# Hybrid layer step: gated convolution, recurrent attention, merge, norms, embedding gate

A Trainium2 kernel in Tile, and a series of changes to it. Each change is traced through the code, then its result is given.

The kernel walks three token blocks from `plan()`, and for each one runs `path_b` over eight heads, `path_a`, a merge, an output product, two norms and a final gate. Weight products run on TensorE as three matmuls over `hi` and `lo` parts of float32 operands, and many are seven-product block schemes listed in `PRODUCTS` and `IN_TURN`. Activations live in one ring of `RING` equal slots with tag `r`, half-width temporaries in tag `hf`, weights in pool `wp`, and sums in eight PSUM banks split between `psg` and `psa`; rows that are needed later are spilled to DRAM tiles. Work of one phase is placed among the matmuls of another through the `hooks` list, which `path_b` and `spread_out` fill and `hook()` empties. Tracked tile accesses order writers and readers, and a tile takes its slot at its first write.

## The inputs

The reference program's inputs, by name, type and shape:

~~~text
x_prompt: float32 [1, 2048, 1024]
x_sample: float32 [1, 64, 1024]
state_conv: float32 [1, 1, 2, 1024]
state_hgrn: float32 [1, 1, 8, 128, 128]
p_prompt: float32 [1, 1, 2048, 256]
p_sample: float32 [1, 1, 64, 256]
w_in: float32 [1, 1024, 10240]
conv_w: float32 [1, 3, 1024]
lb_raw: float32 [2, 1024]
g_pre: float32 [1, 1024]
g_onorm: float32 [1, 1024]
w_a_out: float32 [1, 1024, 1024]
w_b_out: float32 [1, 1024, 1024]
w_o: float32 [1, 1024, 1024]
g_post: float32 [1, 1024]
g_ple: float32 [1, 1024]
w_ple_gate: float32 [1, 1024, 1024]
w_ple_proj: float32 [1, 256, 1024]
~~~

## The kernel

This version passes the check below. Parts that the changes do not touch are left out, as marked.

~~~python
from contextlib import ExitStack, contextmanager, nullcontext
from functools import partial
from itertools import zip_longest
import concourse.bass as bass
import concourse.tile as tile
from concourse import mybir
from concourse.masks import make_identity
from concourse._compat import with_exitstack
F32 = mybir.dt.float32
F32R = mybir.dt.float32r
I32 = mybir.dt.int32
AF = mybir.ActivationFunctionType
ALU = mybir.AluOpType
PSUM = bass.MemoryType.PSUM
DRAM = bass.MemoryType.DRAM
P = 128
D = 1024
KB = D // P
KH = KB // 2
NH = 8
CH = 64
SEQ = 2048
DEC = 64
TOK = SEQ + DEC
PLE = 256
EPS = 1e-6
QK_SCALE = 128 ** -0.5
VA, BA, CA, ZA, QQ, FF, IV, ZB, GA, GB = range(10)
W_A, W_B, W_O, W_G = 80, 88, 96, 104
SIZES = (704, 704, 704)
CUT = SIZES[0] + SIZES[1] - DEC
BMAX = max(SIZES)
HMAX = 384
RING = 51
HALVES = 9
LEAD = 7
def plan():
    out, t0 = [], 0
    for n in SIZES:
        runs, groups = [], []
        for lo, hi, sample in ((0, CUT, False), (CUT, CUT + DEC, True), (CUT + DEC, TOK, False)):
            a, b = max(lo, t0) - t0, min(hi, t0 + n) - t0
            if a < b:
                runs.append((a, b - a, sample))
                for o in range(a, b, 2 * CH):
                    groups.append(dict(off=o, len=min(2 * CH, b - o), sample=sample, first=t0 + o == 0, end=o + 2 * CH >= b))
        npair = sum(g["len"] == 2 * CH for g in groups)
        assert all(g["len"] == 2 * CH for g in groups[:npair])
        parts = [groups[i : min(i + 4, npair)] for i in range(0, npair, 4)] + [[g] for g in groups[npair:]]
        halves = [dict(t0=t0 + o, off=o, n=n // 2) for o in (0, n // 2)]
        out.append(dict(t0=t0, n=n, runs=runs, npair=npair, parts=parts, groups=groups, segs=halves, last=t0 + n == TOK))
        t0 += n
    return out
PRODUCTS = (
    ("a", "A11", "B11", True, False),
    ("c", "S3", "T3", True, False),
    ("d", "S1", "T1", True, False),
    ("b", "S2", "T2", True, True),
    ("a", "A12", "B21", False, True),
    ("c", "A22", "T4", False, True),
    ("d", "S4", "B22", False, True),
)
IN_TURN = (("A11", "B11"), ("A12", "B21"), ("S2", "T2"), ("S3", "T3"), ("A22", "T4"), ("S1", "T1"), ("S4", "B22"))
@with_exitstack
def hybrid_step(
# ... lines 66 to 74 left out
    s0: bass.AP,
    y_fm: bass.AP,
    conv_p: bass.AP,
    conv_s: bass.AP,
    hgrn_p: bass.AP,
    hgrn_s: bass.AP,
):
    nc = tc.nc
    V, A, G, T, SP = nc.vector, nc.scalar, nc.gpsimd, nc.tensor, nc.sync
    blocks = plan()
    NPART = max(len(b["parts"]) for b in blocks)
    const = ctx.enter_context(tc.tile_pool(name="const", bufs=1))
    wp = ctx.enter_context(tc.tile_pool(name="wp", bufs=4))
    ring = ctx.enter_context(tc.tile_pool(name="ring", bufs=RING))
    small = ctx.enter_context(tc.tile_pool(name="small", bufs=4))
    dram = ctx.enter_context(tc.tile_pool(name="dram", bufs=1, space=DRAM))
    psg = ctx.enter_context(tc.tile_pool(name="psg", bufs=5, space=PSUM))
    psa = ctx.enter_context(tc.tile_pool(name="psa", bufs=3, space=PSUM))
    uid = [0]
    def nm(s):
        uid[0] += 1
        return f"{s}_{uid[0]}"
    wide = [blocks[0]["n"]]
    @contextmanager
    def width_of(bl):
        before, wide[0] = wide[0], bl["n"]
        try:
            yield
        finally:
            wide[0] = before
    def of_block(bl, gen):
        while True:
            with width_of(bl):
                try:
                    next(gen)
                except StopIteration:
                    return
            yield
    def rt(n=None, dt=F32):
        return ring.tile([P, BMAX + 4], dt, tag="r", name=nm("r"))[:, : n or wide[0]]
    def hf(n=None):
        return ring.tile([P, HMAX], F32, tag="hf", name=nm("hf"), bufs=HALVES)[:, : n or wide[0] // 2]
    def ps_attn():
        return psa.tile([P, 512], F32, tag="pa", name=nm("pa"))
    def ps_gemm():
        return psg.tile([P, 512], F32, tag="pg", name=nm("pg"))[:, : wide[0] // 2]
    def spill(kind, j):
        return dram.tile([P, BMAX], F32, tag=f"{kind}{j}", name=nm(kind), bufs=2)[:, : wide[0]]
    ident = const.tile([P, P], F32, tag="ident", name="ident")
    make_identity(nc, ident)
    mhalf = const.tile([P, 1], F32, tag="mhalf", name="mhalf")
    V.memset(mhalf, -0.5)
    vec = const.tile([P, 9, KB], F32, tag="vec", name="vec")
    g_pre, g_on, g_post, g_ple = (vec[:, i, :] for i in range(4))
    cw = [vec[:, 4 + i, :] for i in range(3)]
    caus = const.tile([P, 2, P], I32, tag="caus", name="caus")
    keep = const.tile([P, BMAX], F32, tag="keep", name="keep")
    atts = [
        const.tile([P, max(len(b["parts"][i]) for b in blocks if i < len(b["parts"])), P], F32, tag=f"att{i}", name=f"att{i}") for i in range(NPART)
    ]
    lbt = const.tile([P, 4, KB], F32, tag="lbt", name="lbt")
    lb, omlb, nomlb, tmp = (lbt[:, i, :] for i in range(4))
    lb0, lb1 = vec[:, 7, :], vec[:, 8, :]
    hist_p = const.tile([P, KB, 2], F32, tag="histp", name="hist_p")
    V.memset(hist_p, 0.0)
    hist_s = const.tile([P, KB, 2], F32, tag="hists", name="hist_s")
    states = [None] * NH
    lone = [const.tile([P, 1, P], F32, tag=f"lone{i}", name=f"lone{i}") for i in range(3)]
    def constants():
# ... lines 144 to 163 left out
        V.reciprocal(tmp, tmp)
        V.tensor_tensor(lb, lb, tmp, ALU.mult)
        V.tensor_scalar(omlb, lb, -1.0, 1.0, ALU.mult, ALU.add)
        V.tensor_scalar(nomlb, lb, 1.0, -1.0, ALU.mult, ALU.add)
    def split(src, hi, lo):
        return A.copy(hi, src).ins, V.tensor_tensor(lo, src, hi.bitcast(F32), ALU.subtract).ins
    def split_rt(src):
        hi, lo = (rt(src.shape[-1], F32R) for _ in range(2))
        split(src, hi, lo)
        return hi, lo
    def load_raw(src):
        raw = wp.tile([P, 4, P], F32, tag="raw", name=nm("raw"), bufs=5)
        SP.dma_start(raw, src)
        return raw
    lows, turn = {}, [0]
    def low_tile():
        turn[0] += 1
        if turn[0] % 7 in (1, 3, 5):
            return sum_tile(F32R)
        return wp.tile([P, 4, P], F32R, tag="lo", name=nm("lo"))
    def sum_tile(dt=F32):
        return wp.tile([P, 4, P], dt, tag="s", name=nm("s"), bufs=3)
    def split_w(raw, key=None, queue=SP):
        hi = wp.tile([P, 4, P], F32R, tag="hi", name=nm("hi"), bufs=5)
        if key in lows:
            lo = low_tile()
            A.copy(hi, raw)
            SP.dma_start(lo.bitcast(F32), lows[key])
            return hi, lo
        lo = wp.tile([P, 4, P], F32R, tag="lo", name=nm("lo"))
        split(raw, hi, lo)
        if key is not None:
            lows[key] = dram.tile([P, 4, P], F32, tag=f"lo{key}", name=nm("low"), bufs=1)
            queue.dma_start(lows[key], lo.bitcast(F32))
        return hi, lo
    def load_w(idx, anew=False):
        parts = []
        for half_ in range(2):
            raw = load_raw(w_blk[idx, half_])
            with tc.high_priority():
                unread = W_A <= idx < W_O and (idx % KB < KH or half_ == 0)
                parts.append(split_w(raw, None if anew or unread else (idx, half_)))
        return parts
    last, hooks, copies, adds = [None], [], [None], [None]
    def placed():
        return tc.issue_after(last[0]) if last[0] is not None else nullcontext()
    def paced(dma):
        tc.add_manual_dep(
            dma.ins, last[0].name, mybir.DependencyInfo(mybir.DependencyClass.Sync, mybir.DependencyReason.DATA), reason="paced"
        )
    def behind_all(marks):
        order = ExitStack()
        for ins in marks:
            order.enter_context(tc.issue_after(ins))
        return order
    def hook():
        if hooks:
            step = hooks.pop(0)
            if step is not None:
                step()
    def run(gen, n=None):
        for i, _ in enumerate(gen):
            if n is not None and i + 1 == n:
                break
    sums = {}
    def keep_sum(name, i1, s, queue):
        sums.setdefault(i1, {})[name] = dram.tile([P, 4, P], F32, tag=f"{name}_{i1}", name=nm(name), bufs=1)
        queue.dma_start(sums[i1][name], s)
        return split_w(s, (i1, name), queue)
    def kept_w(i1, i2, name, anew=False):
        keys = dict(A11=(i1, 0), A12=(i1, 1), A22=(i2, 1))
        if name in keys:
            return split_w(load_raw(w_blk[keys[name]]), None if anew else keys[name])
        return split_w(load_raw(sums[i1][name]), (i1, name))
    def combined(i1, i2, first):
        queue = SP if first else G
        with tc.high_priority():
            if not first and i1 in sums:
                return {n: kept_w(i1, i2, n) for _, n, _, _, _ in PRODUCTS}
            a11, a21, a22, a12 = (load_raw(w_blk[i, h]) for i, h in ((i1, 0), (i2, 0), (i2, 1), (i1, 1)))
            out = dict(A11=split_w(a11, (i1, 0), queue))
            def total(name, x, y, op):
                s = sum_tile()
                V.tensor_tensor(s, x, y, op)
                out[name] = keep_sum(name, i1, s, queue)
                return s
            total("S3", a11, a21, ALU.subtract)
            s1 = total("S1", a21, a22, ALU.add)
            s2 = total("S2", s1, a11, ALU.subtract)
            out["A12"] = split_w(a12, (i1, 1), queue)
            out["A22"] = split_w(a22, (i2, 1), queue)
            total("S4", a12, s2, ALU.subtract)
            return out
    def prepare_sums(firsts, ahead):
        groups = [(idx + g, idx + KH + g) for idx in firsts for g in range(KH)]
        def tile_of(dt=F32):
            return rt(4 * P, dt).rearrange("p (k c) -> p k c", c=P)
        def load(i1, i2):
            out = [tile_of() for _ in range(4)]
            for t, (i, h) in zip(out, ((i1, 0), (i2, 0), (i2, 1), (i1, 1))):
                G.dma_start(t, w_blk[i, h])
            return out
        def keep(name, i1, s):
            sums.setdefault(i1, {})[name] = dram.tile([P, 4, P], F32, tag=f"{name}_{i1}", name=nm(name), bufs=1)
            lows[i1, name] = dram.tile([P, 4, P], F32, tag=f"lo{name}_{i1}", name=nm("low"), bufs=1)
            G.dma_start(sums[i1][name], s)
            lo = sum_tile(F32R) if ahead else tile_of(F32R)
            split(s, lo, lo)
            G.dma_start(lows[i1, name], lo.bitcast(F32))
        nxt = load(*groups[0])
        yield
        for n, (i1, _) in enumerate(groups):
            a11, a21, a22, a12 = nxt
            if ahead and n + 1 < len(groups):
                nxt = load(*groups[n + 1])
            V.tensor_tensor(a22, a21, a22, ALU.add)
            keep("S1", i1, a22)
            V.tensor_tensor(a21, a11, a21, ALU.subtract)
            keep("S3", i1, a21)
            V.tensor_tensor(a11, a22, a11, ALU.subtract)
            keep("S2", i1, a11)
            V.tensor_tensor(a12, a12, a11, ALU.subtract)
            keep("S4", i1, a12)
            if not ahead and n + 1 < len(groups):
                nxt = load(*groups[n + 1])
            yield
    def sgroup(i1, i2, hc, sink, first, mid=None, by_k=False):
        w = combined(i1, i2, first)
        ps, got = {}, {}
        def product(n, ks):
            bank, block, operand, start, _ = PRODUCTS[n]
            if bank not in ps:
# ... lines 296 to 329 left out
    def half(t, h):
        w = t.shape[-1] // 2
        return t[:, h * w : (h + 1) * w]
    def whole(x, y):
        if y is None:
            return x
        t = hf()
        V.tensor_tensor(t, x, y, ALU.add)
        return t
    def into(dst, x, y):
        if y is None:
            A.copy(dst, x)
        else:
            V.tensor_tensor(dst, x, y, ALU.add)
    def plain_group(i1, i2, hs, sink, raws=None, between=None):
        w, ps = {}, {}
        def split_of(c, h):
            key = ((i1, i2)[c], h)
            raw = raws[c, h] if raws else load_raw(w_blk[key])
            with nullcontext() if raws else tc.high_priority():
                w[c, h] = split_w(raw, key)
        for c, h in ((0, 0), (1, 0)) if between else ((0, 0), (0, 1), (1, 0), (1, 1)):
            with behind_all(() if between else summed[2 + c]):
                split_of(c, h)
        def add(c, ks):
            for k in ks:
                hi, lo = w[c, k // KH]
# ... lines 357 to 377 left out
    def narrow(src):
        one = rt(dt=F32R)
        split(src, half(one, 0), half(one, 1))
        return half(one, 0), half(one, 1)
# ... lines 382 to 391 left out
    def in_turn(stages, operand):
        todo = [(st, n) for st in stages for n in range(7)]
        made = {0: operand}
        def prepare(i, k):
            if i < len(todo):
                st, n = todo[i]
                made.setdefault(i, []).append(operand_of(st["raw"], IN_TURN[n][1], k))
        for i, (st, n) in enumerate(todo):
# ... lines 400 to 402 left out
            for g in range(KH):
# ... lines 404 to 411 left out
                for k in range(KH):
                    xhi, xlo = xs[k]
                    add(hi[:, k, :], xhi, start=start and k == 0, stop=False)
                    add(hi[:, k, :], xlo, start=False, stop=False)
                    last[0] = add(lo[:, k, :], xhi, start=False, stop=k == KH - 1).ins
# ... lines 417 to 430 left out
                elif n == 5:
                    p5 = hf()
                    with tc.high_priority():
                        A.copy(p5, ps)
# ... lines 435 to 440 left out
            yield st["idx"], n
    def mm3(ps, w, act, k, c, ks=range(KB)):
        hi, lo = w[k // 4]
        xhi, xlo = act[k]
        T.matmul(ps, hi[:, k % 4, :], xhi[:, c], start=k == ks[0], stop=False)
        T.matmul(ps, hi[:, k % 4, :], xlo[:, c], start=False, stop=False)
        last[0] = T.matmul(ps, lo[:, k % 4, :], xhi[:, c], start=False, stop=k == ks[-1]).ins
    def cols_of(s):
        return slice(s["off"], s["off"] + s["n"])
    def gemm(idx, act, segs, anew=False):
        w = load_w(idx, anew)
        outs = []
        for s in segs:
            ps = ps_gemm()
            for k in range(KB):
                mm3(ps, w, act, k, cols_of(s))
            outs.append(ps)
            hook()
        return outs
    def gemm_late(idxs, act, segs, late):
        ws = [load_w(i) for i in idxs]
        pss = [[ps_gemm() for _ in segs] for _ in idxs]
        ks = [(late + 1 + k) % KB for k in range(KB)]
        for part in (ks[:-1], ks[-1:]):
            with placed() if len(part) == 1 else nullcontext():
                for row, w in zip(pss, ws):
                    for ps, s in zip(row, segs):
                        for k in part:
                            mm3(ps, w, act, k, cols_of(s), ks)
        return pss
    def gemm_by_k(idxs, act, segs, anew=False):
        ws = [load_w(i, anew) for i in idxs]
        pss = [[ps_gemm() for _ in segs] for _ in idxs]
        for k in range(KB):
            for row, w in zip(pss, ws):
                for ps, s in zip(row, segs):
                    mm3(ps, w, act, k, cols_of(s))
            if k % 2:
                hook()
        return pss
    def gemms(idx0, act, segs, by_k=False, late=KB - 1):
        j0, j1 = 0, KB
        if len(segs) > 1:
            yield from gemm_late([idx0, idx0 + 1], act, segs, late)
            j0 = 2
        if by_k:
# ... lines 487 to 491 left out
    def tiles_of(n):
        return [(i, min(i * P, n - P)) for i in range((n + P - 1) // P)]
    def rstd_of(ms_ap, out_ap, scale, start=0):
        scaled = V.tensor_scalar(out_ap, ms_ap, scale, EPS, ALU.mult, ALU.add).ins
        shape = [out_ap.shape[0], out_ap.shape[1]]
        G.tensor_tensor(out_ap, out_ap, mhalf[start : start + shape[0], :].to_broadcast(shape), ALU.pow)
        return scaled
    def cols_tile(n):
        return small.tile([P, (n + P - 1) // P], F32, tag=f"cols{n}", name=nm("cols"))
# ... lines 501 to 506 left out
    def spread_all(cols):
        rs = rt()
        for h in range(2):
            A.copy(half(rs, h), spread(cols[h], wide[0] // 2))
        return rs
# ... lines 512 to 521 left out
    def rms(acc, out, segs, copy=A.copy):
        cols = [col_rstd(acc[:, cols_of(sg)], sg["n"]) for sg in segs]
        yield
        for sg, col in zip(segs, cols):
            copy(out[:, cols_of(sg)], spread(col, sg["n"]))
        yield
    def sum_squares(j, src, acc, n):
# ... lines 529 to 534 left out
    def load_x(bl, k):
        t = rt()
        G.dma_start(t, x_fm[k * P : (k + 1) * P, bl["t0"] : bl["t0"] + bl["n"]])
        return t
    def row_rstd(bl, out):
        out.extend(cols_tile(s["n"]) for s in bl["segs"])
        todo = [(cols, s["t0"] + o, i) for cols, s in zip(out, bl["segs"]) for i, o in tiles_of(s["n"])]
        nxt = []
        for n in range(0, len(todo) + 2, 2):
            now, nxt = nxt, []
            for cols, o, i in todo[n : n + 2]:
                xts = [rt(512), rt(512)]
                for q, xt in enumerate(xts):
                    G.dma_start(xt, x_tok[o : o + P, q * 512 : q * 512 + 512])
                nxt.append((cols, i, xts))
            for cols, i, xts in now:
                sc = small.tile([P, 2], F32, tag="ss2", name=nm("ss2"))
                with behind_all(copies):
                    for q, xt in enumerate(xts):
                        A.activation(xt, xt, AF.Square, accum_out=sc[:, q : q + 1])
                V.tensor_tensor(sc[:, 0:1], sc[:, 0:1], sc[:, 1:2], ALU.add)
                rstd_of(sc[:, 0:1], cols[:, i : i + 1], 1.0 / D)
            yield
    def sums_of(hc, pair):
        return split_sums(hc, *add_sums(pair))
# ... lines 560 to 576 left out
    def scaled_x(xk, k, rs):
        return V.scalar_tensor_tensor(xk, xk, g_pre[:, k : k + 1], rs, ALU.mult, ALU.mult)
    def operands(hc, rs, load):
        for i in range(KH):
            pair = []
            for k in (i, i + KH):
                pair.append(load(k))
                scaled_x(pair[-1], k, rs)
            hc["B11"].append(narrow(half(pair[0], 0)))
            sums_of(hc, pair)
            hi, lo = split_rt(pair[1])
            hc["B21"].append((half(hi, 0), half(lo, 0)))
            hc["B22"].append((half(hi, 1), half(lo, 1)))
            yield
# ... lines 591 to 614 left out
    def new_operands():
        return {operand: [] for _, _, operand, _, _ in PRODUCTS}
    def gate_sink(outs):
# ... lines 618 to 626 left out
        return sink
    def keep_gates(kept, kind, j, outs):
        for q, t in enumerate(outs):
            kept[kind, j + q] = spill(f"g{kind}_", j + q)
            G.dma_start(kept[kind, j + q], t)
    def gates(bl, hc, kept, first):
        groups = [(kind, j) for kind in (GA, GB) for j in range(0, KB, 2)]
        for kind, j in groups[: -1 if first else None]:
            outs = [rt(), rt()]
            sgroup(kind * 8 + j, kind * 8 + j + 1, hc, gate_sink(outs), first, by_k=(kind, j) == groups[0] and not first)
            keep_gates(kept, kind, j, outs)
            yield
# ... lines 639 to 672 left out
            def sink_z(c, h, x, y):
                if c == 1:
                    into(half(b, h), x, y)
                else:
                    A.activation(half(z, h), whole(x, y), AF.Silu)
# ... lines 678 to 683 left out
    def chunks(t):
        return t.rearrange("p (c t) -> p c t", t=CH)
    def head_prep(bl, hc, hd, first, hs):
# ... lines 687 to 689 left out
        def sink_f(c, h, x, y):
            if c == 0:
                A.activation(half(sf, h), whole(x, y), AF.Sigmoid)
            else:
                into(half(qe, h), x, y)
# ... lines 695 to 704 left out
        qc = small.tile([P, 2, BMAX // CH], F32, tag="qc", name=nm("qc"))
# ... lines 706 to 723 left out
            def pairs(x, at):
                return x[:, : nsw * P].rearrange("p (c e h t) -> p c e h t", e=2, h=2, t=CH)[:, :, :, at, :]
# ... lines 726 to 739 left out
        def sink_v(c, h, x, y):
            if c == 1:
                into(half(vt, h), x, y)
            else:
                A.activation(half(z, h), whole(x, y), AF.Silu)
        sgroup(ZB * 8 + hd, IV * 8 + hd, hc, sink_v, first, mid=scaled)
        return dict(eq=eq, f=f, ka=ka, kb=kb, qe=qe, qx=qx, vt=vt, z=z, last=bl["last"], carry=None)
    def cols3(t, nt):
        return t[:, : nt * P].rearrange("p (g c) -> p g c", c=P)
    def head_attn(ip, gs, d, hd):
# ... lines 750 to 755 left out
        def tile3(i=None):
            if single and i is not None:
                return lone[i]
            if nt == 1:
                return small.tile([P, 1, P], F32, tag="one", name=nm("one"), bufs=5)
            return cols3(rt(nt * P), nt)
        def cols(t, g):
            end = g["off"] + ln
            return t[:, end - P : end]
        def firsts(t, o, n):
            return t[:, o : o + n * P].rearrange("p (g c t) -> p g c t", c=2, t=CH)[:, :, 0, :]
# ... lines 767 to 805 left out
        if sample:
            cur = small.tile([P, P], F32, tag="s0", name=nm("s0"), bufs=1)
# ... lines 808 to 810 left out
        for i, g in enumerate(gs):
# ... lines 812 to 816 left out
            else:
                prevs.append(cur)
                V.scalar_tensor_tensor(ss[:, i, :], cur, d["f"][:, c : c + 1], u, ALU.mult, ALU.add)
            cur = ss[:, i, :]
        if g["end"]:
            end = small.tile([P, P], F32, tag="state", name=nm("state"), bufs=NH + 1)
# ... lines 823 to 833 left out
        with placed():
            for i, g in enumerate(gs):
                dst = p_o[:, i * P : i * P + P]
                T.matmul(dst, att[:, i, :], v[:, i, :], start=True, stop=prevs[i] is None)
                if prevs[i] is not None:
                    T.matmul(dst, cols(d["qx"], g), prevs[i], start=False, stop=True)
        on = tile3(2)
        ms = small.tile([P, 4], F32, tag="ms", name=nm("ms"))
# ... lines 842 to 844 left out
        rstd_of(ms[rows, :nt], ms[rows, :nt], 1.0 / P, P - ln)
        V.tensor_tensor(on[rows], po3[rows], ms[rows, :nt].unsqueeze(2).to_broadcast([ln, nt, P]), ALU.mult)
        yield
        p_t = ps_attn()
# ... lines 849 to 851 left out
        c = slice(o0, o0 + n)
        V.scalar_tensor_tensor(z[:, c], p_t[:, P - ln : P - ln + n], g_on[:, hd : hd + 1], z[:, c], ALU.mult, ALU.mult)
        yield
    def path_b(bl, hc, first, kept, fills, hs):
        def keep_z(hd, z):
            kept["o", hd] = spill("o", hd)
            G.dma_start(kept["o", hd], z)
        for hd in range(NH):
            d = head_prep(bl, hc, hd, first, hs)
            if not (first and hd == 0):
                next(fills, None)
            assert not hooks
            attn = [head_attn(i, gs, d, hd) for i, gs in enumerate(bl["parts"])]
            hooks.extend([None] * 3 if first and hd == 0 else [])
            for step in range(4):
                hooks.extend(partial(next, g) for g in attn)
                if step == 2:
                    hooks.extend([None] * (2 if first and hd == 0 else 1))
            hooks.append(partial(keep_z, hd, d["z"]))
    def load_p(bl, queue):
        raws = [rt(bl["n"]), rt(bl["n"])]
        for k, raw in enumerate(raws):
            queue.dma_start(raw, p_fm[k * P : (k + 1) * P, bl["t0"] : bl["t0"] + bl["n"]])
        return raws
    def ple(bl, ph, kept, held=None, shared=False):
        for j in range(KB):
            if held is not None:
                hi, lo = held[j]
            else:
                raw = wp.tile([P, 4, P], F32, tag="raw", name=nm("raw"), bufs=5)[:, :2, :]
                SP.dma_start(raw, w_ple[j])
                with tc.high_priority():
                    hi = wp.tile([P, 4, P], F32R, tag="hi", name=nm("hi"), bufs=5)[:, :2, :]
                    lo = low_tile()[:, :2, :]
                    A.copy(hi, raw)
                    SP.dma_start(lo.bitcast(F32), lows["p", j])
            t = rt()
            for s in bl["segs"]:
                pp, c = ps_attn()[:, : s["n"]], cols_of(s)
                for k, (xhi, xlo) in enumerate(ph):
                    T.matmul(pp, hi[:, k, :], xhi[:, c], start=k == 0, stop=False)
                    T.matmul(pp, hi[:, k, :], xlo[:, c], start=False, stop=False)
                    last[0] = T.matmul(pp, lo[:, k, :], xhi[:, c], start=False, stop=k == 1).ins
                with tc.high_priority():
                    if shared and j < 4 and s is bl["segs"][1]:
                        V.tensor_copy(t[:, c], pp)
                    else:
                        copied = copies[0] = A.copy(t[:, c], pp).ins
            if bl["last"]:
                kept["p", j] = t
            else:
                kept["p", j] = spill("p", j)
                G.dma_start(kept["p", j], t)
                if not shared:
                    lows["p", j] = dram.tile([P, 2, P], F32, tag=f"lop{j}", name=nm("low"), bufs=1)
# ... lines 907 to 909 left out
            yield
    def reload(d, pace=False):
        t = rt()
        dma = G.dma_start(t, d)
        if pace:
            paced(dma)
        return t
    def merge(bl, a, kept, extra):
        segs = bl["segs"]
        ob, m, mg, loaded = [], [], [], {}
        def fetch(kind, j):
            if j < KB:
                loaded[kind, j] = reload(kept[kind, j])
        fetch(GA, 0)
        fetch("o", 0)
        for j, pss in enumerate(gemms(W_A, a, segs)):
            fetch(GA, j + 1)
            fetch("o", j + 1)
            if j == KB - 1:
                fetch(GB, 0)
            sg = loaded.pop((GA, j))
            for s, ps in zip(segs, pss):
                V.tensor_tensor(sg[:, cols_of(s)], ps, sg[:, cols_of(s)], ALU.mult)
            m.append(sg)
            ob.append(split_rt(loaded.pop(("o", j))))
            if j in (2, 4, 6):
                next(extra, None)
        for j, pss in enumerate(gemms(W_B, ob, segs)):
            fetch(GB, j + 1)
            sg = loaded.pop((GB, j))
            for s, ps in zip(segs, pss):
                V.tensor_tensor(sg[:, cols_of(s)], ps, sg[:, cols_of(s)], ALU.mult)
            V.tensor_tensor(sg, sg, m[j], ALU.add)
            mg.append(split_rt(sg))
            if j in (0, 2, 4, 6, 7):
                next(extra, None)
        return mg
    def merge_in_turn(a, kept, mg, made):
        ob, m = [], []
        def gated(v, x, y):
            V.tensor_tensor(v, whole(x, y), v, ALU.mult)
        def sink_a(g, c, h, x, y):
            gated(half(m[g + c * KH], h), x, y)
        def sink_b(g, c, h, x, y):
            j = g + c * KH
            gated(half(mg[j], h), x, y)
            V.tensor_tensor(half(mg[j], h), half(mg[j], h), half(m[j], h), ALU.add)
            made(j, h)
        def loads(idx, n):
            kind, tiles = {
                (W_A, -1): (GA, m),
                (W_A, 1): (GA, m),
                (W_A, 3): ("o", ob),
                (W_A, 5): ("o", ob),
                (W_A, 6): (GB, mg),
                (W_B, 1): (GB, mg),
            }.get((idx, n), (None, m))
            if kind is not None:
                tiles.extend(reload(kept[kind, j], n >= 0) for j in range(len(tiles), len(tiles) + KH))
        return [
            dict(idx=W_A, raw=a, sink=sink_a, anew=("A11", "A12")),
            dict(idx=W_B, raw=ob, sink=sink_b, anew=("A11", "A12")),
        ], loads
    def final_out(segs, mg, xo, acc, late):
        for j, pss in enumerate(gemms(W_O, mg, segs, True, late)):
            xo.append(rt())
            for s, ps in zip(segs, pss):
                A.copy(xo[j][:, cols_of(s)], ps)
            if j < KB - 2:
                sum_squares(j, xo[j], acc, wide[0])
            yield
        for j in range(KB - 2, KB):
            sum_squares(j, xo[j], acc, wide[0])
        yield
    def out_in_turn(mg, xo, acc):
        xo.extend(rt() for _ in range(KB))
        begun = set()
        def sink(g, c, h, x, y):
            v = half(xo[g + c * KH], h)
            into(v, x, y)
            sum_squares(int(h in begun), v, half(acc, h), wide[0] // 2)
            begun.add(h)
        return dict(idx=W_O, raw=mg, sink=sink, anew=())
    def final_norm(bl, segs, xo, acc, h2, kept, raw=False, common=None):
        common = {} if common is None else common
        if not common:
            common.update(tiles=[rt(), rt(), rt()], xks=[])
        c = slice(segs[0]["off"], segs[-1]["off"] + segs[-1]["n"])
        n = len(segs) * segs[0]["n"]
        (acc2, rs, rs2), xks = common["tiles"], common["xks"]
        ahead = 3 if bl["last"] else 4
        def fetch(upto):
            while len(xks) < min(upto, KB):
                xks.append(load_x(bl, len(xks)))
        fetch(ahead)
        copy = V.tensor_copy if bl["last"] else A.copy
        yield from rms(acc, rs, segs, copy)
        for j in range(KB):
            fetch(ahead + j + 1)
            xj = xo[j][:, c]
            V.scalar_tensor_tensor(xj, xj, g_post[:, j : j + 1], rs[:, c], ALU.mult, ALU.mult)
            V.tensor_tensor(xj, xj, xks[j][:, c], ALU.add)
            for i in (j - 1,) if 0 < j < KB - 1 else (j - 1, j) if j else ():
                sum_squares(i, xo[i][:, c], acc2[:, c], n)
            yield
        yield from rms(acc2, rs2, segs, copy)
        for j in range(KB):
            xj = xo[j][:, c]
            if kept is not None:
                kept["x", j] = spill("x", j)
                G.dma_start(kept["x", j], xo[j])
            if len(h2) <= j:
                h2.append(rt() if raw else (rt(dt=F32R), rt(dt=F32R)))
            t = h2[j] if raw else rt()
            V.scalar_tensor_tensor(t[:, c], xj, g_ple[:, j : j + 1], rs2[:, c], ALU.mult, ALU.mult)
            if not raw:
                split(t[:, c], h2[j][0][:, c], h2[j][1][:, c])
            elif kept is not None:
                kept["h2", j] = spill("h2", j)
                G.dma_start(kept["h2", j], t)
                h2[j] = None
            yield
    def final_gate(bl, segs, h2, kept, queue=G):
        nxt = reload(kept["p", 0])
        for j in range(KB):
            pj, xj = nxt, reload(kept["x", j])
            pss = gemm(W_G + j, h2, segs)
            nxt = reload(kept["p", j + 1]) if j + 1 < KB else None
            for s, ps in zip(segs, pss):
                gate = hf()
                A.activation(gate, ps, AF.Sigmoid)
                V.tensor_tensor(pj[:, cols_of(s)], pj[:, cols_of(s)], gate, ALU.mult)
            V.tensor_tensor(pj, pj, xj, ALU.add)
            queue.dma_start(y_fm[j * P : (j + 1) * P, bl["t0"] : bl["t0"] + bl["n"]], pj)
            yield
    def rows_again(kept, h2):
        for _ in range(2):
            for j in range(len(h2), len(h2) + KH):
                hi, lo = rt(dt=F32R), rt(dt=F32R)
                paced(G.dma_start(lo.bitcast(F32), kept["h2", j]))
                h2.append((hi, lo))
            yield
            for hi, lo in h2[-KH:]:
                split(lo.bitcast(F32), hi, lo)
            yield
    def gate_in_turn(bl, h2, xo, kept):
        def sink(g, c, h, x, y):
            j = g + c * KH
            v = whole(x, y)
            gate = hf() if y is None else v
            A.activation(gate, v, AF.Sigmoid)
            V.tensor_tensor(gate, gate, half(kept["p", j], h), ALU.mult)
            V.tensor_tensor(gate, gate, half(xo[j], h), ALU.add)
            w = bl["n"] // 2
            o = bl["t0"] + h * w
            (SP if (c, h) == (0, 1) else G).dma_start(y_fm[j * P : (j + 1) * P, o : o + w], gate)
        return dict(idx=W_G, raw=h2, sink=sink, anew=())
    def spread_out(*plans):
        def steps(todo):
            with behind_all(m for m in copies + adds if m is not None):
                for gen, n in todo:
                    run(gen, n)
        for counts in zip_longest(*(plan for _, plan in plans), fillvalue=0):
            todo = [(gen, n) for (gen, _), n in zip(plans, counts) if n]
            hooks.append(partial(steps, todo) if todo else None)
# ... lines 1075 to 1077 left out
    with tc.high_priority():
# ... lines 1079 to 1082 left out
        def ask_ple(*js):
            for j in js:
                SP.dma_start(raws[j], w_ple[j])
        def ask_x(n):
            for k in range(len(xs), len(xs) + n):
                xs.append(rt())
                SP.dma_start(xs[k], x_fm[k * P : (k + 1) * P, : wide[0]])
        def ask_w(h):
            for c in range(2):
                w1[c, h] = load_raw(w_blk[GB * 8 + KB - 2 + c, h])
# ... lines 1093 to 1104 left out
        def held_split(j):
            both = rt(4 * P, F32R).rearrange("p (h k c) -> p h k c", h=2, c=P)
            held.append((both[:, 0], both[:, 1]))
            return split(raws[j], *held[j])
        def split_p(raws):
            out = [tuple(rt(raw.shape[-1], F32R) for _ in range(2)) for raw in raws]
            return out, [split(raw, *hl) for raw, hl in zip(raws, out)][-1]
        ph, done = split_p(ph0)
        with behind_all(done):
            done = [held_split(j) for j in range(2)][-1]
    first_ple = ple(blocks[0], ph, kepts[0], held, True)
    acc, rs = rt(), rt()
    def add_square(k):
# ... lines 1118 to 1121 left out
        return ends
    for n, ks in enumerate(((0,), (1, 2), (3, 4), (5,), (6,), (7,))):
        with behind_all(done):
            for k in ks:
                done = add_square(k)
        with placed():
# ... lines 1128 to 1144 left out
    def next_k():
        run(ops, 1)
        with placed():
            run(second_ple, 1)
    outs = [rt(), rt()]
    with behind_all(done):
        plain_group(GB * 8 + KB - 2, GB * 8 + KB - 1, hs, gate_sink(outs), w1, next_k)
    keep_gates(kepts[0], GB, KB - 2, outs)
    run(second_ple)
    run(ops)
    constants()
    fills = gates(blocks[0], hc, kepts[0], True)
    for bi, bl in enumerate(blocks):
        first, kept = bi == 0, kepts[bi]
        segs = bl["segs"]
        wide[0] = bl["n"]
        path_b(bl, hc, first, kept, fills, hs if first else None)
        run(fills)
        a = []
        nxt = None if bl["last"] else blocks[bi + 1]
        cols, a_first = [], []
        rows = of_block(nxt, row_rstd(nxt, cols)) if nxt else iter(())
        sums_ahead = prepare_sums((W_A, W_B), True) if first else prepare_sums((W_O,), False) if nxt else iter(())
        gate_sums = prepare_sums((W_G,), False) if nxt and not first else iter(())
        def side(rows, sums_):
            for j in range(KB):
                if 1 <= j <= 4:
                    next(rows, None)
                if j >= 3:
                    next(sums_, None)
                yield
        def ready():
            a_first.extend(narrow(half(t, 0)) for t in a[:KH])
        path_a(bl, hc, a, first, side(rows, iter(()) if first else sums_ahead), None if first else ready)
        assert not hooks
        if first:
            next(sums_ahead)
        mg, xo, h2, acc = [], [], [], rt()
        if first:
            mg = merge(bl, a, kept, sums_ahead)
        else:
            parts = [None] * KB
            def made(j, h):
                if nxt:
                    if parts[j] is None:
                        parts[j] = rt(dt=F32R), rt(dt=F32R)
                    split(half(mg[j], h), *(half(t, h) for t in parts[j]))
            stages, loads = merge_in_turn(a, kept, mg, made)
            if not nxt:
                stages.append(out_in_turn(mg, xo, acc))
                rows2 = []
                again = of_block(blocks[bi - 1], rows_again(kepts[bi - 1], rows2))
            loads(W_A, -1)
            for idx, n in in_turn(stages, a_first):
                loads(idx, n)
                if idx == W_O and n in (0, 2, 3, 5):
                    next(again)
                if (idx, n) == (W_O, 4):
                    common = {}
                    norms = [of_block(bl, final_norm(bl, [s], xo, acc, h2, None, True, common)) for s in segs]
                    spread_out((norms[0], (1, 0, 1, 1, 1, 1, 1, 1)))
            if nxt:
                mg = parts
        if nxt:
            hc = new_operands()
            with width_of(nxt):
                ops = of_block(nxt, operands(hc, spread_all(cols), partial(load_x, nxt)))
            for j, _ in enumerate(final_out(segs, mg, xo, acc, KB - 1 if first else KH - 1)):
                if j in (0, 2, 3, 4, 5):
                    next(gate_sums, None)
                if j in (1, 3, 5, 7):
                    run(ops, 1)
            fills = of_block(nxt, gates(nxt, hc, kepts[bi + 1], False))
            norm = of_block(bl, final_norm(bl, segs, xo, acc, h2, kept, not first))
            spread_out((norm, (0, 1, 0, 0, 1) + (0, 1, 0) * (KB - 1) + (0, 1) + (0, 1, 0, 0, 1) + (0, 1) * KB))
            run(fills, LEAD)
            assert not hooks
            if first:
                run(final_gate(bl, segs, h2, kept))
        else:
            spread_out((norms[0], (3, 0, 0, 1, 1, 2, 2, 2, 2)), (norms[1], (0, 1, 1, 0, 1, 1, 2, 2, 2, 1, 1, 2, 2, 2, 2)))
            raws = load_p(bl, G)
            gate = final_gate(blocks[bi - 1], blocks[bi - 1]["segs"], rows2, kepts[bi - 1], SP)
            for j, _ in enumerate(of_block(blocks[bi - 1], gate)):
                if j == 3:
                    ph = [split_rt(raw) for raw in raws]
            run(ple(bl, ph, kept))
            assert not hooks
            first_rows = [narrow(half(t, 0)) for t in h2[:KH]]
            run(in_turn([gate_in_turn(bl, h2, xo, kept)], first_rows))
    G.dma_start(conv_p, hist_p)
    G.dma_start(conv_s, hist_s)
def kernel(**inputs):
# ... lines 1238 to 1241 left out
    def blocked(w):
        k, n = w.shape
        return w.reshape(k // P, P, n // P, P).transpose(2, 1, 0, 3)
    def tokens(prompt, sample):
        return np.concatenate([prompt[:CUT], sample, prompt[CUT:]], 0)
# ... lines 1247 to 1262 left out
    arrays = {k: np.ascontiguousarray(v) for k, v in arrays.items()}
    outs = dict(y_fm=(D, TOK), conv_p=(P, KB, 2), conv_s=(P, KB, 2), hgrn_p=(NH, P, P), hgrn_s=(NH, P, P))
    nc = bacc.Bacc("TRN2", target_bir_lowering=False, num_devices=1)
    args = {k: nc.dram_tensor(k, a.shape, mybir.dt.from_np(a.dtype), kind="ExternalInput").ap() for k, a in arrays.items()}
    args |= {k: nc.dram_tensor(k, s, F32, kind="ExternalOutput").ap() for k, s in outs.items()}
    with tile.TileContext(nc) as tc:
        hybrid_step(tc, **args)
    r = run_bass_kernel_spmd(nc, [arrays], core_ids=[0]).results[0]
    y = np.ascontiguousarray(r["y_fm"].T)
    conv = [np.ascontiguousarray(r[k].transpose(2, 1, 0)).reshape(1, 1, 2, D) for k in ("conv_p", "conv_s")]
    st = [r[k].reshape(1, 1, NH, P, P) for k in ("hgrn_p", "hgrn_s")]
    xp = np.concatenate([y[:CUT], y[CUT + DEC :]], 0).reshape(1, SEQ, D)
    return xp, y[CUT : CUT + DEC].reshape(1, DEC, D), conv[0], st[0], conv[1], st[1]
~~~

## The check

Each version is built for the chip and then run in the instruction-level simulator with its race detector on. The run must end, and the outputs must be finite and agree with the reference within bounds. A version can fail by a data race (a PSUM bank conflict among them), a semaphore race, a deadlock, NaN or inf, wrong values, a read of memory that it has not written, or a refusal by the build. The simulator fills memory that was never written with NaN and refuses most reads of bytes that still belong to an earlier tile. Tile gives a tile its slot at its first write; tiles of one tag take their slots in the order in which the code first writes them, while other ready work may be reordered; a deadlock over slots is found when the kernel is built.

## Change 1, to the kernel above

~~~diff
--- before.py
+++ after.py
@@ -1030,17 +1030,18 @@
                 h2[j] = None
             yield
     def final_gate(bl, segs, h2, kept, queue=G):
-        nxt = reload(kept["p", 0])
+        def fetch(j):
+            return [reload(kept[kind, j]) for kind in "xp"] if j < KB else None
+        nxt = fetch(0)
         for j in range(KB):
-            pj, xj = nxt, reload(kept["x", j])
             pss = gemm(W_G + j, h2, segs)
-            nxt = reload(kept["p", j + 1]) if j + 1 < KB else None
+            (xj, pj), nxt = nxt, fetch(j + 1)
+            t = rt()
             for s, ps in zip(segs, pss):
-                gate = hf()
-                A.activation(gate, ps, AF.Sigmoid)
-                V.tensor_tensor(pj[:, cols_of(s)], pj[:, cols_of(s)], gate, ALU.mult)
-            V.tensor_tensor(pj, pj, xj, ALU.add)
-            queue.dma_start(y_fm[j * P : (j + 1) * P, bl["t0"] : bl["t0"] + bl["n"]], pj)
+                A.activation(t[:, cols_of(s)], ps, AF.Sigmoid)
+            V.tensor_tensor(t, pj, t, ALU.mult)
+            V.tensor_tensor(t, t, xj, ALU.add)
+            queue.dma_start(y_fm[j * P : (j + 1) * P, bl["t0"] : bl["t0"] + bl["n"]], t)
             yield
     def rows_again(kept, h2):
         for _ in range(2):
~~~

The change makes `final_gate` fetch the `x` and `p` rows of `kept` together one step ahead, and builds the result in a new `rt` tile `t` instead of in `pj` with `hf` gates. Two things are to be checked: whether the ring's 51 slots serve the added tiles without a circular wait, and whether both segments of `t` are written before the full-width multiply reads it.

`reload` takes one `rt` tile, so `fetch` takes two; at step `j` rows `j` and `j + 1` and `t` stand together, five tiles. Row `j` ends with two `V.tensor_tensor` lines and a store, which need no new slot. In block 0, with `hooks` empty, `h2` holds 16 tiles and the next `hc` 28 (seven operands of four rows, a hi and a lo half each): 49 of 51. In the last block `rows2` holds 16, `xo` 8, `acc`, `acc2`, `rs` and `rs2` 4, `raws` and `ph` 6, and `xks` with the new `h2` at most 10, since `norms[1]` gives back x rows in the hooks where `norms[0]` claims `h2` rows. With the five that is 49 too.

The segments are columns 0 to 351 and 352 to 703. The inner loop issues both `A.activation(t[:, cols_of(s)], ps, AF.Sigmoid)` writes, and `V.tensor_tensor(t, pj, t, ALU.mult)` follows it. That line reads all of `t`, so it depends on both writes, and the stored tile is the gate times `p` plus `x` in all 704 columns.

Verdict: it passes the check.

Result: the version passed the check.

## Change 2, to the kernel above

This one passes the check and is taken as given; a later change starts from it.

~~~diff
--- before.py
+++ after.py
@@ -184,7 +184,7 @@
     def sum_tile(dt=F32):
         return wp.tile([P, 4, P], dt, tag="s", name=nm("s"), bufs=3)
     def split_w(raw, key=None, queue=SP):
-        hi = wp.tile([P, 4, P], F32R, tag="hi", name=nm("hi"), bufs=5)
+        hi = wp.tile([P, 4, P], F32R, tag="hi", name=nm("hi"))
         if key in lows:
             lo = low_tile()
             A.copy(hi, raw)
@@ -460,7 +460,7 @@
     def gemm_late(idxs, act, segs, late):
         ws = [load_w(i) for i in idxs]
         pss = [[ps_gemm() for _ in segs] for _ in idxs]
-        ks = [(late + 1 + k) % KB for k in range(KB)]
+        ks = [k for k in range(KB) if k != late] + [late]
         for part in (ks[:-1], ks[-1:]):
             with placed() if len(part) == 1 else nullcontext():
                 for row, w in zip(pss, ws):
@@ -881,7 +881,7 @@
                 raw = wp.tile([P, 4, P], F32, tag="raw", name=nm("raw"), bufs=5)[:, :2, :]
                 SP.dma_start(raw, w_ple[j])
                 with tc.high_priority():
-                    hi = wp.tile([P, 4, P], F32R, tag="hi", name=nm("hi"), bufs=5)[:, :2, :]
+                    hi = wp.tile([P, 4, P], F32R, tag="hi", name=nm("hi"))[:, :2, :]
                     lo = low_tile()[:, :2, :]
                     A.copy(hi, raw)
                     SP.dma_start(lo.bitcast(F32), lows["p", j])
@@ -1164,8 +1164,7 @@
         nxt = None if bl["last"] else blocks[bi + 1]
         cols, a_first = [], []
         rows = of_block(nxt, row_rstd(nxt, cols)) if nxt else iter(())
-        sums_ahead = prepare_sums((W_A, W_B), True) if first else prepare_sums((W_O,), False) if nxt else iter(())
-        gate_sums = prepare_sums((W_G,), False) if nxt and not first else iter(())
+        sums_ahead = prepare_sums((W_A, W_B), True) if first else prepare_sums((W_O,) if nxt else (W_G,), False)
         def side(rows, sums_):
             for j in range(KB):
                 if 1 <= j <= 4:
@@ -1210,13 +1209,11 @@
             with width_of(nxt):
                 ops = of_block(nxt, operands(hc, spread_all(cols), partial(load_x, nxt)))
             for j, _ in enumerate(final_out(segs, mg, xo, acc, KB - 1 if first else KH - 1)):
-                if j in (0, 2, 3, 4, 5):
-                    next(gate_sums, None)
                 if j in (1, 3, 5, 7):
                     run(ops, 1)
             fills = of_block(nxt, gates(nxt, hc, kepts[bi + 1], False))
             norm = of_block(bl, final_norm(bl, segs, xo, acc, h2, kept, not first))
-            spread_out((norm, (0, 1, 0, 0, 1) + (0, 1, 0) * (KB - 1) + (0, 1) + (0, 1, 0, 0, 1) + (0, 1) * KB))
+            spread_out((norm, (0, 1, 0, 1) + (0, 1, 0) * KB + (0, 1, 0, 1) + (0, 1) * KB))
             run(fills, LEAD)
             assert not hooks
             if first:
~~~

## Change 3, on top of change 2

This one passes the check and is taken as given; some later changes start from it.

~~~diff
--- before.py
+++ after.py
@@ -27,11 +27,11 @@
 QK_SCALE = 128 ** -0.5
 VA, BA, CA, ZA, QQ, FF, IV, ZB, GA, GB = range(10)
 W_A, W_B, W_O, W_G = 80, 88, 96, 104
-SIZES = (704, 704, 704)
+SIZES = (768, 704, 640)
 CUT = SIZES[0] + SIZES[1] - DEC
 BMAX = max(SIZES)
-HMAX = 384
-RING = 51
+HMAX = BMAX // 2
+RING = 47
 HALVES = 9
 LEAD = 7
 def plan():
@@ -1213,7 +1213,7 @@
                     run(ops, 1)
             fills = of_block(nxt, gates(nxt, hc, kepts[bi + 1], False))
             norm = of_block(bl, final_norm(bl, segs, xo, acc, h2, kept, not first))
-            spread_out((norm, (0, 1, 0, 1) + (0, 1, 0) * KB + (0, 1, 0, 1) + (0, 1) * KB))
+            spread_out((norm, (0, 1, 0, 0, 1) + (0, 1, 0) * (KB - 1) + (0, 1) + (0, 1, 0, 0, 1) + (0, 1) * KB))
             run(fills, LEAD)
             assert not hooks
             if first:
~~~

## Change 4, on top of change 3

~~~diff
--- before.py
+++ after.py
@@ -460,7 +460,7 @@
     def gemm_late(idxs, act, segs, late):
         ws = [load_w(i) for i in idxs]
         pss = [[ps_gemm() for _ in segs] for _ in idxs]
-        ks = [k for k in range(KB) if k != late] + [late]
+        ks = [(late + 1 + k) % KB for k in range(KB)]
         for part in (ks[:-1], ks[-1:]):
             with placed() if len(part) == 1 else nullcontext():
                 for row, w in zip(pss, ws):
@@ -1213,7 +1213,7 @@
                     run(ops, 1)
             fills = of_block(nxt, gates(nxt, hc, kepts[bi + 1], False))
             norm = of_block(bl, final_norm(bl, segs, xo, acc, h2, kept, not first))
-            spread_out((norm, (0, 1, 0, 0, 1) + (0, 1, 0) * (KB - 1) + (0, 1) + (0, 1, 0, 0, 1) + (0, 1) * KB))
+            spread_out((norm, (0, 1, 0, 1) + (0, 1, 0) * KB + (0, 1, 0, 1) + (0, 1) * KB))
             run(fills, LEAD)
             assert not hooks
             if first:
~~~

The change makes `gemm_late` start at the row after `late` and wrap round, and moves several `norm` steps one hook earlier. Two things are to be checked: whether the matmuls in the rotated `ks` order find their operand rows written without a circular wait, and whether the ring's 47 slots serve the tiles that the earlier `norm` steps write among the gates of the next block.

`merge` leaves `late` at `KB - 1`, and `final_out` passes the same for block 0; there both formulas give rows 0 to 7. Only block 1 passes `KH - 1`, so its `ks` becomes 4, 5, 6, 7, 0, 1, 2, 3, each row once. Those rows are `parts`, which `made` fills in the `W_B` stage, earlier in the code and from nothing of `W_O`; each matmul waits backwards only. The four sums take four `ps_gemm` banks of five. `mm3` starts each at `ks[0]`, and a start clears the written-bits of one whole bank, as the Trainium skill's "PSUM — Partial Sum Buffer" page states, so it touches its own sum alone.

While `fills` runs, `hc` holds seven operands of four rows, a hi and a lo half each, 28 tiles, and `outs` 2. `final_norm` holds 15 in its first loop: `xo` 8, `rs`, `acc2`, five x rows. Its last loop in block 0 ends with 16 `h2` tiles and `t`, 17, `xo[7]` and `rs2` having been read. The sum is at most 47 at any hook.

Verdict: it passes the check.

Result: the version passed the check.

## Change 5, on top of change 3

~~~diff
--- before.py
+++ after.py
@@ -1213,7 +1213,7 @@
                     run(ops, 1)
             fills = of_block(nxt, gates(nxt, hc, kepts[bi + 1], False))
             norm = of_block(bl, final_norm(bl, segs, xo, acc, h2, kept, not first))
-            spread_out((norm, (0, 1, 0, 0, 1) + (0, 1, 0) * (KB - 1) + (0, 1) + (0, 1, 0, 0, 1) + (0, 1) * KB))
+            spread_out((norm, (0, 1, 0, 1) + (0, 1, 0) * KB + (0, 1, 0, 1) + (0, 1) * KB))
             run(fills, LEAD)
             assert not hooks
             if first:
~~~

The change moves several of the 20 `norm` steps one hook earlier in the `spread_out` plan and shortens that plan from 49 hooks to 48. Two things are to be checked: whether the ring's 47 slots serve the tiles of `norm` and `fills` in their new first-write order without a circular wait, and whether all steps of `norm` have run when `assert not hooks` is reached.

`outs`, two ring tiles, end with the spills in `keep_gates`, which need nothing of `norm`; `final_norm` reads `acc`, `xo` and `x_fm`, nothing of `gates`. Beside both stands `hc`: seven operands of four rows, a hi and a lo half each, 28 tiles. The first loop of `final_norm` holds `xo` 8, `rs`, `acc2` and five x rows, 15. In block 0 row `j` of the last loop has `8 - j` rows of `xo`, `rs2`, `2 * j` tiles of `h2` and `t`. Writing `t` ends `xo[j]`, and at row 7 `rs2`, before the pair is written, so the most is 17. Block 1 spills and drops each `h2` row. 28 + 17 + 2 is 47, enough in every order of the hooks.

`final_norm` yields 2 + 8 + 2 + 8 = 20 times, and the new plan holds 20 ones in 4 + 24 + 4 + 16 = 48 hooks. The version it starts from empties 49 in the same `run(fills, LEAD)`, so 48 are emptied, and no instruction follows the twentieth yield.

Verdict: it passes the check.

Result: the version passed the check.

## Change 6, to the kernel above

~~~diff
--- before.py
+++ after.py
@@ -1216,7 +1216,7 @@
                     run(ops, 1)
             fills = of_block(nxt, gates(nxt, hc, kepts[bi + 1], False))
             norm = of_block(bl, final_norm(bl, segs, xo, acc, h2, kept, not first))
-            spread_out((norm, (0, 1, 0, 0, 1) + (0, 1, 0) * (KB - 1) + (0, 1) + (0, 1, 0, 0, 1) + (0, 1) * KB))
+            spread_out((norm, (0, 1, 0, 1) + (0, 1, 0) * KB + (0, 1, 0, 1) + (0, 1) * KB))
             run(fills, LEAD)
             assert not hooks
             if first:
~~~

The change moves several of the 20 `norm` steps one hook earlier in the `spread_out` plan, with block sizes and `RING` as they were. Two things are to be checked: whether the ring's 51 slots serve the tiles of `norm` and `fills` in their new first-write order without a circular wait, and whether all steps of `norm` have run when `assert not hooks` is reached.

`gates` reads `hc` and claims two `outs` tiles, which `keep_gates` spills without help from `norm`. `hc` is seven operands of four rows, a hi and a lo half each: 28 tiles. In its first loop `final_norm` holds `xo` 8, `rs`, `acc2` and five x rows, 15. In its last loop, for block 0, row 7 finds 14 `h2` tiles, `xo[7]` and `rs2`; `t` makes 17, its write ends `xo[7]` and `rs2`, and the last pair makes 17 again. Block 1 has `raw` true and drops each `h2` row after its spill. The largest sum is 28 + 17 + 2, 47 of 51, from whichever hook a step runs.

`final_norm` yields 2 + 8 + 2 + 8 = 20 times, and the new plan has as many ones. Its hooks number 4 + 24 + 4 + 16 = 48, against 5 + 21 + 2 + 5 + 16 = 49 in the kernel above. There `run(fills, LEAD)` empties all 49, so it calls `hook()` at least 49 times and empties 48. No instruction follows the twentieth yield.

Verdict: it passes the check.

Result: the version passed the check.
